# A change to a kernel

A Trainium2 kernel in raw Bass. Each change is traced through the code before it is run; then its result is given, and at the end why.

## The inputs

From the reference program:

~~~python
D_MODEL = 1024
BATCH = 1
SEQ = 128
DEPTH = 2
DEC_BATCH = 1
DEC_SEQ = 512
PAST_LEN = 128
GRID_W = 64
N_HEADS = 8
HEAD_DIM = 64
W_ATT = N_HEADS * HEAD_DIM
NA_ROWS = 8
NA_COLS = 16
NA_SPAN = 2 * NA_COLS
ROPE_BASE = 10000.0
Q_BLOCK = 128
W_CONV = 512
CONV_K = 31
W_POOL = 512
POOL_WINDOWS = (2, 4, 8, 16)
POOL_GROUP = W_POOL // len(POOL_WINDOWS)
W_SGU = 512
SGU_GROUPS = 4
SGU_GROUP_W = W_SGU // SGU_GROUPS
SGU_CHUNK = 128
N_BRANCH = 4
BRANCH_W = 512
N_EXPERTS = 16
EC_CAPACITY = 2
D_EXPERT = 1024
EPS = 1e-6
NEG_INF = -1e30
IN_SIZES = (W_ATT, W_ATT, W_ATT, 2 * W_CONV, W_POOL, W_SGU, W_SGU, N_BRANCH * D_MODEL)
D_IN = sum(IN_SIZES)
IN_SPLITS = tuple(int(s) for s in np.cumsum(IN_SIZES)[:-1])
kernel_name = "hybrid_diffusion_parallel_mixer_step"
_drawn_inputs = setup_inputs
def setup_inputs(seed: int = 0) -> dict:
    key = jax.random.key(seed)
    ks = iter(jax.random.split(key, 40))
    nrm = lambda shape, s: jax.random.normal(next(ks), shape, jnp.float32) * s
    D = D_MODEL
    return {
        'x_prompt': nrm((BATCH, SEQ, D), 1.0),
        'x_sample': nrm((DEC_BATCH, DEC_SEQ, D), 1.0),
        'cache_k': nrm((DEC_BATCH, DEPTH, N_HEADS, PAST_LEN, HEAD_DIM), 1.0),
        'cache_v': nrm((DEC_BATCH, DEPTH, N_HEADS, PAST_LEN, HEAD_DIM), 1.0),
        'c': nrm((DEC_BATCH, D), 1.0),
        'c_ctx': nrm((D,), 1.0),
        'w_ada': nrm((DEPTH, D, 6 * D), 0.5 * D ** -0.5),
        'b_ada': nrm((DEPTH, 6 * D), 0.02),
        'norm1_g': 1.0 + nrm((DEPTH, D), 0.02),
        'w_in': nrm((DEPTH, D, D_IN), D ** -0.5),
        'rpb': nrm((DEPTH, N_HEADS, 2 * NA_ROWS - 1, 2 * NA_COLS - 1), 0.1),
        'conv_w': nrm((DEPTH, CONV_K, W_CONV), CONV_K ** -0.5),
        'conv_b': nrm((DEPTH, W_CONV), 0.02),
        'conv_ln_g': 1.0 + nrm((DEPTH, W_CONV), 0.02),
        'conv_ln_b': nrm((DEPTH, W_CONV), 0.02),
        'pool_w': nrm((DEPTH, len(POOL_WINDOWS), POOL_GROUP, POOL_GROUP), POOL_GROUP ** -0.5),
        'pool_scale': 1.0 + nrm((DEPTH, W_POOL), 0.02),
        'sgu_ln_g': 1.0 + nrm((DEPTH, W_SGU), 0.02),
        'sgu_ln_b': nrm((DEPTH, W_SGU), 0.02),
        'sgu_w': nrm((DEPTH, SGU_GROUPS, SGU_CHUNK, SGU_CHUNK), SGU_CHUNK ** -0.5),
        'sgu_b': 1.0 + nrm((DEPTH, SGU_GROUPS, SGU_CHUNK), 0.02),
        'w_branch': nrm((DEPTH, N_BRANCH, BRANCH_W, D), BRANCH_W ** -0.5),
        'w_out': nrm((DEPTH, D, D), D ** -0.5),
        'norm2_g': 1.0 + nrm((DEPTH, D), 0.02),
        'w_router': nrm((DEPTH, D, N_EXPERTS), D ** -0.5),
        'w1': nrm((DEPTH, N_EXPERTS, D, D_EXPERT), D ** -0.5),
        'w3': nrm((DEPTH, N_EXPERTS, D, D_EXPERT), D ** -0.5),
        'w2': nrm((DEPTH, N_EXPERTS, D_EXPERT, D), D_EXPERT ** -0.5),
        'final_g': 1.0 + nrm((D,), 0.02),
    }
def setup_inputs(seed=0):
    import zlib
    import numpy as np
    out = dict(_drawn_inputs(seed))
    spreads = {}
    factors = {'cache_k': 3.915,
     'cache_v': 3.288,
     'norm1_g': 2.902,
     'rpb': 8.0,
     'conv_b': 7.116,
     'conv_ln_g': 8.0,
     'conv_ln_b': 21.395,
     'pool_scale': 8.0,
     'sgu_ln_g': 8.0,
     'sgu_ln_b': 8.0,
     'sgu_b': 8.0,
     'norm2_g': 6.863,
     'final_g': 7.448}
    for name, (base, spread) in spreads.items():
        noise = np.random.default_rng([zlib.crc32(name.encode()), seed]).standard_normal(out[name].shape)
        drawn = base * np.exp(spread * noise) if base else spread * noise
        out[name] = __import__('jax').numpy.asarray(drawn.astype(out[name].dtype))
    for name, factor in factors.items():
        out[name] = (out[name] * factor).astype(out[name].dtype)
    return out
~~~

## The kernel

This version passes the check below. Parts that the changes do not touch are left out, as marked.

~~~python
from contextlib import ExitStack
import numpy as np
import concourse.bass as bass
from concourse import mybir
F32 = mybir.dt.float32
U32 = mybir.dt.uint32
ALU = mybir.AluOpType
ACT = mybir.ActivationFunctionType
AX = mybir.AxisListType.X
P = 128
LAYERS = 2
D = 1024
KC = D // P
LAT, CTX = 512, 128
TOK = LAT + CTX
HALF = TOK // 2
TT = TOK // P
HEADS, HD = 8, 64
PAIRS = HEADS // 2
GRID_W, ROWS, COLS = 64, LAT // 64, 16
BW = 512
BC = BW // P
TAPS = 31
CPAD = TAPS // 2
CLEN = LAT + CPAD + CTX
CCTX = LAT + CPAD
PPAD = 8
PLEN = PPAD + LAT + PPAD + CTX + PPAD
# ... lines 29 to 35 left out
SLOTS = 3
# ... lines 37 to 41 left out
ADA_BLOCKS = 12
ADA_EARLY = (4, 4)
PHASES = ("conv0", "conv1", "pool", "u", "v", "q", "k", "val")
GATE_ORDER = (2, 3, 1, 0)
# ... lines 46 to 50 left out
for _l in range(LAYERS):
    TILES.append([])
    for _name in PHASES:
        _n = ada_phase(_l, _name)
# ... lines 55 to 59 left out
GATE_PAIRS = KC // 2 * 4
HK = KC // 2
for _l in range(LAYERS):
    _order = [("ada", _n) for _n in range(ADA_EARLY[0])] if _l == 0 else []
    for _name in PHASES:
        _n = ada_phase(_l, _name)
        _order += [(_name, 0)] if (_l, _name) != (0, "conv0") else []
        _order += [("ada", _n)] if _n is not None else []
    _order += [("sums", 0)] + [("pair", _p) for _p in range(GATE_PAIRS)]
    MIX_ORDER.append(_order + [("out", 0), ("out", 1)])
NEXT_ADA = [("ada", _n) for _n in range(ADA_EARLY[1])]
EXP_BLOCKS = 6
# ... lines 72 to 100 stand in the diff
    return l * -(-(EXP_BLOCKS * NE - SLOTS - (n - SLOTS) % STAGES) // STAGES) + (n - SLOTS) // STAGES
def blocks_of(i):
    return [2 * i, 2 * i + 1, None] if i < 2 else [FIRST_BLOCKS + 3 * (i - 2) + b for b in range(3)]
# ... lines 104 to 116 left out
PER_LAYER = dict(
    x_stored=16, x_back=16, params_in=16, cache_in=32, ffn_zeroed=32, pads_zero=1,
    tile_done=33, conv_sig=8, conv_in=8, pool_in=8, u_ready=4, zv_ready=5, q_in=8, k_in=8, v_in=8,
    conv_summed=1, conv_mean=1, conv_centred=8, conv_var=1, conv_norm=6, conv_ready=4,
# ... lines 121 to 127 stand in the diff
    y_done=32, y_copied=33, y_turned=33, y_scaled=34, ffn_in0=16, ffn_in1=16, ffn_turned=12, ffn_added=24, half_added=3)
def _layout(parts):
    at, out = 0, {}
# ... lines 131 to 134 left out
PAR, NPAR = _layout([("b_ada", 48), ("g1", KC), ("g2", KC), ("conv_b", BC), ("conv_g", BC),
# ... lines 136 to 144 left out
def step_kernel(nc, a):
    with ExitStack() as ctx:
# ... lines 147 to 150 left out
        ring = sb("ring", SLOTS * 4096)
# ... lines 152 to 154 left out
        region_b = sb("region_b", 3 * BC * TOK + BC * 656)
        region_r = sb("region_r", 7168)
        params = sb("params", NPAR)
# ... lines 158 to 165 left out
        PS = [ctx.enter_context(nc.psum_tensor(f"ps{i}", [P, 2, 512], F32)) for i in range(4)]
        def par(name, n):
            return params[:, PAR[name]:PAR[name] + n]
# ... lines 169 to 178 left out
        br_att = region_b[:, 0:2560].rearrange("p (c t) -> p c t", c=BC)
        br_pool = region_b[:, 2560:5120].rearrange("p (c t) -> p c t", c=BC)
        br_sgu = region_b[:, 5120:7680].rearrange("p (c t) -> p c t", c=BC)
        br_conv = region_b[:, 7680:7680 + BC * 656].rearrange("p (c t) -> p c t", c=BC)
# ... lines 183 to 199 left out
        ck = region_r[:, 4608:5120].rearrange("p (c t) -> p c t", c=PAIRS)
# ... lines 201 to 203 left out
        prob = sq[:, 0:2 * 448].rearrange("p (b s) -> p b s", b=2)
        prob_t = [[sig[:, TOK + c * P:TOK + (c + 1) * P] for c in range(4)],
                  [sq[:, 896 + c * P:896 + (c + 1) * P] for c in range(3)] + [sig[:, TOK + 512:TOK + 640]]]
# ... lines 207 to 212 stand in the diff
        def pair_weights(l, p):
            at = PAIR_SLOTS[l][p % 2] * 4096
            return ring[:, at:at + 2048].rearrange("p (k n) -> p k n", k=KC), \
                ring[:, at + 2048:at + 3072].rearrange("p (k n) -> p k n", k=BC)
        gv = region_x[:, 2560:5120].rearrange("p (t c) -> p t c", t=TT)
        mixed = region_x[:, 1920:2560]
        ctx_sq = sig[:, 128:128 + KC * CTX].rearrange("p (k t) -> p k t", k=KC)
# ... lines 220 to 223 left out
        merged = region_x[:, :].rearrange("p (k t) -> p k t", k=KC)
# ... lines 225 to 250 left out
        slot_loaded = [sem(f"slot_loaded{i}") for i in range(SLOTS)]
        slot_used = [sem(f"slot_used{i}") for i in range(SLOTS)]
# ... lines 253 to 260 left out
        names = """x_stored x_back params_in cache_in ffn_zeroed dve_step pool_step
            squared square_used norm_sum var_ready root_ready xr_ready h_ready hc_ready ada_rows ada_row_in ada_turned ada_part_in ada_half mod_sum mod_ready
            tile_done conv_sig conv_in pool_in u_ready zv_ready q_in k_in v_in
            pads_zero conv_summed conv_mean conv_centred conv_var conv_norm conv_ready
# ... lines 265 to 271 stand in the diff
            y_done y_copied y_turned y_scaled ffn_in0 ffn_in1 ffn_turned ffn_added half_added""".split()
        S = {n: sem(n) for n in names}
        block = ctx.enter_context(nc.Block())
        def linker(eng, own):
            n = {}
            def inc(ins, name=own, by=1):
                n[name] = n.get(name, 0) + by
                ins.then_inc(S[name], by)
                return n[name]
            def link(ins, name=own):
                eng.wait_ge(S[name], inc(ins, name))
            return link, inc
        def needs(eng, l):
            def need(name, n):
                eng.wait_ge(S[name], l * PER_LAYER[name] + n)
            return need
        @block.sync
        def _(sp):
            def load(n, src):
                s = SLOT_OF[n]
                sp.wait_ge(slot_used[s], FILL_OF[n] + 1)
                sp.dma_start(ring[:, s * 4096:s * 4096 + src.shape[1]], src).then_inc(slot_loaded[s], 16)
            for half in range(2):
                at = slice(half * KC * TOK // 2, (half + 1) * KC * TOK // 2)
                sp.dma_start(region_m[:, at], a["x0"][:, at]).then_inc(x_in[half], 16)
            for slot in range(SLOTS):
                sp.sem_inc(slot_used[slot], 1)
            for l in range(LAYERS):
# ... lines 300 to 305 left out
                def load_stage(n):
                    if n >= SLOTS + STAGES:
                        before = EXP_AT[l] + n - STAGES
                        sp.wait_ge(slot_loaded[SLOT_OF[before]], 16 * (FILL_OF[before] + 1))
                    at = (n - SLOTS) % STAGES
                    sp.dma_start(stage[at], expert_block(n)).then_inc(stage_in[at], 16)
                whole = 0
                for n, (name, p) in enumerate(MIX_ORDER[l]):
                    if name == "sums":
# ... lines 315 to 325 stand in the diff
                for n in range(SLOTS):
                    load(EXP_AT[l] + n, expert_block(n))
                need("h2_turned", TT)
                load_stage(SLOTS + 2)
                need("h2_stored", 16 * TT)
                for n in range(SLOTS + 3, EXP_BLOCKS * NE):
                    load_stage(n)
                last = EXP_AT[l] + EXP_BLOCKS * NE - 2
                sp.wait_ge(slot_loaded[SLOT_OF[last]], 16 * (FILL_OF[last] + 1))
                for half, each in enumerate((16 * (NE - 1), 16)):
                    sp.wait_ge(rows_added[half], (l + 1) * each)
                    sp.dma_start(ffn_tok[:, :, half * 512:(half + 1) * 512], a["ffn"][:, :, half * 512:(half + 1) * 512])\
                        .then_inc(S[f"ffn_in{half}"], 16)
# ... lines 339 to 344 left out
        def _(pe):
            pending = []
            def mm(*args, **kw):
                ins = pe.matmul(*args, **kw)
                if pending:
                    ins.then_inc(slot_used[pending.pop(0)], 1)
                return ins
            def weights(n, turns=0):
                s = SLOT_OF[n]
                pe.wait_ge(slot_loaded[s], 16 * (FILL_OF[n] + 1 + turns))
                return ring[:, s * 4096:(s + 1) * 4096].rearrange("p (k n) -> p k n", k=KC)
            def read(n):
                pending.append(SLOT_OF[n])
            def columns(split):
                return ((0, 0, HALF), (1, HALF, TOK)) if split == "half" else ((0, 0, LAT), (1, LAT, TOK))
# ... lines 360 to 363 left out
            def norm_sum(key):
                if key[0] == "mix":
                    pe.wait_ge(S["square_used"], ADD_AT[key] + KC - 1)
                    mm(PS[2][:, 0, :], ones, rstd[:, 0:LAT], start=True, stop=True).then_inc(S["norm_sum"], 1)
# ... lines 368 to 386 left out
            def layer(l):
                need = needs(pe, l)
                block_at = BLOCK_AT[l]
# ... lines 390 to 596 left out
                def after_gate(i):
                    if i <= 2:
                        turn_values() if i == 0 else mix_tokens(2 * i - 1)
                        return
                    if 4 <= i < len(units) + 4:
                        weigh_values(i - 4)
                    if i < len(units) + 3:
                        turn_probs(i - 3, 0)
                def after_branch(i):
                    if i < 2:
                        mix_tokens(2 * i)
                        return
                    if 3 <= i < len(units) + 3:
                        turn_probs(i - 3, 1)
                    if i < len(units) + 2:
                        scores(i - 2)
                def gate_step(bank, w, src, start):
                    for k in range(HK):
                        ins = (pe.matmul if k == HK - 1 else mm)(
# ... lines 616 to 682 stand in the diff
                for m in range(KC):
                    w = weights(block_at["out", m // 4])
                    if m >= 2:
                        need("x_mixed", m - 1)
                    for k in range(KC):
                        last = (pe.matmul if k == KC - 1 else mm)(
                            PS[m % 2][:, 0, :], w[:, k, (m % 4) * P:(m % 4 + 1) * P], merged[:, k, 0:LAT],
                            start=k == 0, stop=k == KC - 1)
                    last.then_inc(S["out_done"], 1)
                for m in range(KC):
# ... lines 693 to 699 left out
                    if m % 4 == 3:
                        last.then_inc(S["ctx_out_done"], 1)
# ... lines 702 to 776 left out
                def turn(*args):
                    ins = pe.transpose(*args)
# ... lines 779 to 866 left out
        def _(sc):
# ... lines 868 to 883 left out
            def modulate(l, norm, chunks=range(KC)):
                at = KC * NORM_AT["mix" if norm else "in", l]
                for k in chunks:
                    sc.wait_ge(S["mod_ready"], mods(l, norm, k))
                    sc.wait_ge(S["xr_ready"], at + k + 1)
                    if k < ACT_CHUNKS:
                        sc.activation(h[:, k, LAT:TOK], h[:, k, LAT:TOK], ACT.Identity, scale=msc[:, norm, k, 1:2],
                                      bias=mod3[:, 24 * norm + k, 1:2])
                    sc.activation(h[:, k, 0:LAT], h[:, k, 0:LAT], ACT.Identity, scale=msc[:, norm, k, 0:1],
                                  bias=mod3[:, 24 * norm + k, 0:1]).then_inc(S["h_ready"], 1)
# ... lines 894 to 902 left out
            def layer(l):
# ... lines 904 to 949 left out
                for g in range(BC):
                    ps = tile_of("pool", g)
                    sc.activation(zp[:, g, PPAD:PPAD + LAT], ps[:, 0, :], ACT.Copy).then_inc(S["pool_in"], 1)
                    sc.activation(zp[:, g, PCTX:PCTX + CTX], ps[:, 1, 0:CTX], ACT.Copy).then_inc(S["pool_in"], 1)
# ... lines 954 to 972 left out
                sc.activation(rstd[:, 0:CLEN], rstd[:, 0:CLEN], ACT.Sqrt).then_inc(S["root_ready"], 1)
                def pool_out(g):
                    need("poolw_done", g + 1)
                    for b, t0, t1 in ((0, 0, LAT), (1, LAT, TOK)):
                        sc.activation(br_pool[:, g, t0:t1], PS[3][:, b, 0:t1 - t0], ACT.Copy,
                                      scale=par("pool_scale", BC)[:, g:g + 1]).then_inc(S["pool_ready"], 1)
                def by_group(phase, m, dst, ctx_dst, scale, name):
                    ps = tile_of(phase, m)
                    sc.activation(group_major(dst), in_rows(ps[:, 0, :]), ACT.Copy, scale=scale).then_inc(S[name], 1)
                    sc.activation(ctx_dst, ps[:, 1, 0:CTX], ACT.Copy, scale=scale).then_inc(S[name], 1)
                    ada_between(phase, m)
                need("x_stored", 16)
                for m in range(PAIRS):
                    by_group("q", m, qs[:, m, 0:LAT], qs[:, m, LAT:TOK], HD ** -0.5, "q_in")
                    if m == 1:
# ... lines 988 to 996 stand in the diff
                for m in range(PAIRS):
                    by_group("val", m, vT[:, m, 0:LAT], vT[:, m, LAT:TOK], 1.0, "v_in")
                need("k_in", 2 * PAIRS)
                sc.dma_start(a["new_k"][l], kctx).then_inc(kv_stored, 16)
                units = attention_units()
                def exp_scores(u, hb):
                    need("s_ready", 2 * u + hb + 1)
                    lo = 320 if units[u][1] is None else 64
                    sc.activation(prob[:, hb, lo:448], prob[:, hb, lo:448], ACT.Exp,
                                  bias=nmax[:, hb:hb + 1], accum_out=rsum[:, hb:hb + 1]).then_inc(S["p_exp"], 1)
                def copy_turned(u, hb):
# ... lines 1008 to 1011 left out
                    if hb == 0:
                        sc.activation(sig[:, TOK:TOK + n * P], PS[2][:, 1, 0:n * P], ACT.Copy).then_inc(S["pt_ready"], 1)
                        return
                    if n == 4:
                        sc.activation(prob_t[1][3], PS[2][:, 1, 3 * P:4 * P], ACT.Copy)
                    n = min(n, 3)
                    sc.activation(sq[:, 896:896 + n * P], PS[2][:, 1, 0:n * P], ACT.Copy).then_inc(S["pt_ready"], 1)
                def copy_product(p, step, bank, m, half):
# ... lines 1020 to 1025 stand in the diff
                def exps(u):
                    if 0 <= u < len(units):
                        exp_scores(u, 0)
                        exp_scores(u, 1)
                def buffer_free(p, m):
                    if p == 0:
                        need("roped", 8) if m == 0 else need("sgu_norm", TT)
                    elif p <= 4:
                        need("br_read", 2 * p - 1 + m)
                    else:
# ... lines 1036 to 1061 stand in the diff
                    if n:
                        turned_probs(i - 2, 0)
                        turned_probs(i - 2, 1)
                        exps(i - 1)
                def square_context(part):
                    need("xc_mixed", part + 1)
                    sc.activation(ctx_sq[:, 4 * part:4 * part + 4, :], x[:, 4 * part:4 * part + 4, LAT:TOK],
                                  ACT.Square).then_inc(S["ctx_squared"], 1)
                def logit_rows_in(part):
                    need("logits", part)
                    b, t0, t1 = ((0, 0, LAT), (1, LAT, TOK))[part - 1]
                    sc.activation(logit_flat[:, t0:t1], PS[3][:, b, 0:t1 - t0], ACT.Copy).then_inc(S["logit_rows"], 1)
# ... lines 1074 to 1077 left out
                def affinities_in(part):
                    need("aff_turned", part)
                    b, t0, t1 = ((0, 0, LAT), (1, LAT, TOK))[part - 1]
                    sc.activation(affT[:, t0:t1], PS[2][0:NE, b, 0:t1 - t0], ACT.Copy).then_inc(S["aff_copied"], 1)
                def h_rows_out(t):
                    need("h2_turned", t + 1)
                    sc.activation(h_tok[:, t, :].rearrange("p (b d) -> p b d", b=2), PS[0][:, :, :],
                                  ACT.Copy).then_inc(S["h2_tok"], 1)
# ... lines 1086 to 1096 left out
                for k in range(KC):
# ... lines 1098 to 1101 left out
                    sc.activation(h[:, k, 0:LAT], h[:, k, 0:LAT], ACT.Identity, scale=msc[:, 1, k, 0:1],
                                  bias=mod3[:, 24 + k, 0:1]).then_inc(S["h_ready"], 1)
# ... lines 1104 to 1110 left out
                for k in range(4):
                    sc.activation(h[:, k, LAT:TOK], h[:, k, LAT:TOK], ACT.Identity, scale=msc[:, 1, k, 1:2],
                                  bias=mod3[:, 24 + k, 1:2]).then_inc(S["hc_act"], 1)
# ... lines 1114 to 1129 left out
                def scale_y(j):
                    e, half = divmod(j, 2)
# ... lines 1132 to 1136 left out
                    sc.activation(y_tok[:, half * 512:(half + 1) * 512], PS[3][0:CAP, 0, :], ACT.Copy,
                                  scale=slot_gate[:, e:e + 1]).then_inc(S["y_scaled"], 1)
# ... lines 1139 to 1164 left out
        def _(v):
# ... lines 1166 to 1198 left out
            def layer(l):
# ... lines 1200 to 1262 left out
                    link(v.tensor_tensor(gv[:, t, :], gv[:, t, :], par("sgu_g", BW), ALU.mult))
# ... lines 1264 to 1287 left out
                    link(v.tensor_tensor(br_sgu[:, g, :], br_sgu[:, g, :], mixed, ALU.mult), "sgu_ready")
# ... lines 1289 to 1304 left out
                def normed(u, hb):
# ... lines 1306 to 1308 left out
                    v.tensor_scalar(prob[:, hb, lo:448], prob[:, hb, lo:448], rinv[:, hb:hb + 1], None,
                                    ALU.mult).then_inc(S["p_norm"], 1)
                def attended(m):
                    need("o_done", 5 * (m + 1))
                    v.tensor_copy(in_rows(br_att[:, m, 0:LAT]), group_major(PS[3][:, 0, :])).then_inc(S["o_ready"], 1)
                    v.tensor_copy(br_att[:, m, LAT:TOK], PS[2][:, 0, 384:512]).then_inc(S["o_ready"], 1)
                def after_gate(i):
                    if 1 <= i <= 2:
                        gate_tokens(2 * i - 1)
                    if i >= 8 and i % 5 == 3:
                        attended((i - 8) // 5)
                def softmax_in(i):
                    if i < 2:
                        gate_tokens(2 * i)
                        return
                    u = i - 2
                    if u == 0:
                        need("prob_pad", 1)
                    if u < len(units):
                        for hb in range(2):
                            biased(u, hb)
                def softmax_out(i):
                    if 0 <= i - 2 < len(units):
                        for hb in range(2):
                            normed(i - 2, hb)
                def sum_products(p, step, copy, bank, m, half, op):
                    need("gate_step", 7 * p + step)
# ... lines 1336 to 1378 stand in the diff
                    need("ctx_out_done", part + 1)
                    for m in range(4 * part, 4 * part + 4):
                        last = v.scalar_tensor_tensor(x[:, m, LAT:TOK], PS[part][:, 1, m % 4 * P:(m % 4 + 1) * P],
                                                      mod3[:, 16 + m, 1:2], x[:, m, LAT:TOK], ALU.mult, ALU.add)
                    link(last, "xc_mixed")
# ... lines 1384 to 1395 left out
                for k in range(KC):
                    if k == 4:
                        mix_context(0)
                    v.tensor_tensor(h[:, k, 0:LAT], x[:, k, 0:LAT], rstd[:, 0:LAT], ALU.mult).then_inc(S["xr_ready"], 1)
                mix_context(1)
                need("ctx_norm_sum", 1)
                link(v.tensor_scalar(rstd[:, LAT:TOK], PS[2][:, 1, 0:CTX], 1.0 / D, EPS, ALU.mult, ALU.add), "ctx_var")
# ... lines 1403 to 1469 left out
                for i in range(HALVES):
                    e, half = divmod(i, 2)
# ... lines 1472 to 1518 left out
        def _(g):
# ... lines 1520 to 1540 left out
            def layer(l):
# ... lines 1542 to 1546 left out
                sums = list(range(0 if l == 0 else ADA_EARLY[l], ADA_BLOCKS))
# ... lines 1548 to 1558 left out
                for c in range(BC):
# ... lines 1560 to 1564 left out
                    src, width = zp[:, c, :], PLEN
                    for d in range(c + 1):
                        dst = (psum_a, psum_b)[d % 2]
                        width -= 1 << d
                        link(g.tensor_tensor(dst[:, 0:width], src[:, 0:width], src[:, 1 << d:(1 << d) + width], ALU.add))
                        src = dst
# ... lines 1571 to 1581 left out
                sums = BLOCK_AT[l]["sums", 0]
                left, right = slice(0, HALF), slice(HALF, TOK)
                g.wait_ge(slot_used[SUM_SLOT], FILL_OF[sums] + 1)
# ... lines 1585 to 1588 left out
                g.tensor_tensor(h_sums[:, 2], h_sums[:, 1], h_high[:, :, left], ALU.subtract)\
                    .then_inc(slot_loaded[SUM_SLOT], 16)
                def weight_sums(p):
                    at = BLOCK_AT[l]["pair", p]
                    g.wait_ge(slot_loaded[SLOT_OF[at]], 16 * (FILL_OF[at] + 1))
                    wg, _ = pair_weights(l, p)
                    w11, w12 = wg[:, 0:HK, 0:P], wg[:, HK:KC, 0:P]
                    w21, w22 = wg[:, 0:HK, P:2 * P], wg[:, HK:KC, P:2 * P]
                    sum1, sum2, sum4 = w_sums[l]
                    def free(step):
                        if p:
                            need("gate_step", 7 * (p - 1) + step)
                        elif step == 2:
                            need("poolw_done", BC)
                        else:
                            need("tile_done", 33)
                    free(2)
                    link(g.tensor_tensor(sum1, w21, w22, ALU.add), "sum_ready")
                    free(4)
                    link(g.tensor_tensor(sum2, sum1, w11, ALU.subtract), "sum_ready")
# ... lines 1609 to 1614 stand in the diff
                def build_bias(head):
                    if head:
                        need("bias_built", 3 * head)
                    g.dma_start(bias_w, a["bias"][l, head]).then_inc(bias_in, 16)
# ... lines 1619 to 1629 left out
                g.tensor_tensor(h_low[:, :, right], h_high[:, :, right], h_low[:, :, right], ALU.subtract)\
                    .then_inc(S["h_third"], 1)
                weight_sums(0)
                build_bias(0)
# ... lines 1634 to 1639 stand in the diff
                        build_bias(head + 1)
                for k in range(4, KC):
                    g.wait_ge(S["mod_ready"], mods(l, 1, k))
                    need("xc_norm", 1)
                    g.tensor_scalar(h[:, k, LAT:TOK], h[:, k, LAT:TOK], msc[:, 1, k, 1:2],
                                    mod3[:, 24 + k, 1:2], ALU.mult, ALU.add).then_inc(S["hc_pool"], 1)
# ... lines 1646 to 1662 left out
                def add_rows(j):
                    e, half = divmod(j, 2)
# ... lines 1665 to 1672 left out
                    g.indirect_dma_start(out=a["ffn_rows"], in_=y_tok[:, half * 512:(half + 1) * 512], in_offset=None,
                                         compute_op=ALU.add,
                                         out_offset=bass.IndirectOffsetOnAxis(ap=slot_half[:, j:j + 1], axis=0))\
                        .then_inc(rows_added[half], 16)
# ... lines 1677 to 1705 left out
def _constants():
    half, nf = HD // 2, HD // 4
# ... lines 1708 to 1748 left out
def kernel(**inputs):
# ... lines 1750 to 1752 left out
    L = LAYERS
# ... lines 1754 to 1760 left out
    at = {name: n for n, name in enumerate(PHASES)}
# ... lines 1762 to 1777 left out
    params = np.zeros((L, P, NPAR), np.float32)
# ... lines 1779 to 1797 left out
    bias = wide[:, :, at_row[:, :, None], at_col[:, None, :]]
# ... lines 1799 to 1826 left out
~~~

## The check

Each version is built for the chip and then run in the instruction-level simulator with its race detector on. The run must end, and the outputs must be finite and agree with the reference within bounds. A version can fail by a data race, a semaphore race, a deadlock, NaN or inf, wrong values, a read of memory that it has not written, or a refusal by the build. The simulator fills memory that was never written with NaN and refuses most reads of bytes that still belong to an earlier tile.

## Change 1, to the kernel above

~~~diff
--- before.py
+++ after.py
@@ -72,29 +72,29 @@
 FIRST_BLOCKS, LOOP_BLOCKS, LAST_BLOCKS = 4, 3 * (HALVES - 2), 2
 STAGES = 4
 SLOT_OF, FILL_OF, MIX_AT, EXP_AT, BLOCK_AT = [], [], [], [], [{}, {}]
-PAIR_SLOTS = [(0, 2), (2, 0)]
+PAIR_SLOTS = [(0, 2), (0, 2)]
 SUM_SLOT = 1
+ADA_SLOTS = (2, 1, 0, 2)
+EXP_SLOTS = [(0, 1, 2), (2, 1, 0)]
 def take(slot, l=None, block=None):
     if block:
         BLOCK_AT[l][block] = len(SLOT_OF)
     FILL_OF.append(SLOT_OF.count(slot))
     SLOT_OF.append(slot)
 for _l in range(LAYERS):
-    _first, _second = PAIR_SLOTS[_l]
-    _turns = ((0, 1, 2), (2, 1, 0))[_l]
     _before = MIX_ORDER[_l].index(("sums", 0))
     MIX_AT.append(len(SLOT_OF))
     for _n, _b in enumerate(MIX_ORDER[_l]):
         if _n < _before:
-            _slot = _turns[_n % SLOTS]
+            _slot = _n % SLOTS
         else:
-            _slot = SUM_SLOT if _b[0] == "sums" or _b == ("out", 1) else PAIR_SLOTS[_l][_b[1] % 2]
+            _slot = SUM_SLOT if _b[0] == "sums" or _b == ("out", 0) else PAIR_SLOTS[_l][0 if _b[0] == "out" else _b[1] % 2]
         take(_slot, _l, _b)
     for _n, _b in enumerate(NEXT_ADA if _l == 0 else []):
-        take((_second, _first, SUM_SLOT)[_n % SLOTS], 1, _b)
+        take(ADA_SLOTS[_n], 1, _b)
     EXP_AT.append(len(SLOT_OF))
     for _n in range(EXP_BLOCKS * NE):
-        take((_second, _first, SUM_SLOT)[_n % SLOTS])
+        take(EXP_SLOTS[_l][_n % SLOTS])
 def tile_count(phase, m):
     return sum(name != "ada" for name, _ in TILES[0][:TILE_AT[0][phase, m] + 1])
 def staged_before(l, n):
@@ -121,7 +121,7 @@
     pool_d=4, poolw_done=4, pool_ready=8, sgu_norm=5, sgu_mixed=4, sgu_ready=4, turned=8, roped=8,
     v_turned=5, v_tok=5, prob_pad=1, bias_built=24,
     s_done=20, s_ready=40, p_exp=40, p_norm=40, p_turned=40, pt_ready=40, o_done=20, o_ready=8,
-    h_third=1, sum_ready=64, gate_step=112, gate_copy=64, gate_sum=64, gate_sig=32, br_done=32, br_read=32, br_used=24, out_done=8, ctx_out_done=2, x_mixed=8, xc_mixed=2, ctx_squared=2, ctx_norm_sum=1, ctx_var=1, ctx_root=1, xc_norm=1, hc_act=4, hc_pool=4,
+    h_third=1, sum_ready=64, gate_step=112, gate_copy=64, gate_sum=64, gate_sig=32, br_done=8, br_terms=12, br_sums=48, br_step=84, br_copy=48, br_sum=48, br_read=32, br_used=24, out_done=8, ctx_out_done=2, x_mixed=8, xc_mixed=2, ctx_squared=2, ctx_norm_sum=1, ctx_var=1, ctx_root=1, xc_norm=1, hc_act=4, hc_pool=4,
     logits=2, logit_rows=2, logit_turned=2, logit_sub=2, aff_exp=2, aff_ready=2, aff_turned=2, aff_copied=2,
     best_found=1, best_turned=1, slot_ready=1, h2_turned=5, h2_tok=5, h2_stored=80,
     rows_turned=34, rows_split=32, xs_parked=32, xs_ready=32, a_done=32, b_done=32, b_used=32, sil_ready=32, act_ready=32,
@@ -207,6 +207,18 @@
         gate = [sig[:, 0:TOK], params[:, PAR["sgu_g"]:PAR["sgu_g"] + TOK]]
         h_sums = ring[:, SUM_SLOT * 4096:SUM_SLOT * 4096 + 3 * HK * HALF].rearrange("p (s k t) -> p s k t", s=3, k=HK)
         h_low, h_high = h[:, 0:HK, :], h[:, HK:KC, :]
+        BK = BC // 2
+        BANKS = [PS[b // 2][:, b % 2, :] for b in range(4)]
+        br_sums = ring[:, PAIR_SLOTS[0][0] * 4096 + 3072:PAIR_SLOTS[0][0] * 4096 + 3840].rearrange(
+            "p (s k n) -> p s k n", s=3, k=BK)
+        br_terms = region_b[:, 2560:4480].rearrange("p (s k t) -> p s k t", s=3, k=BK)
+        branch = [region_b[:, 4480:5120], params[:, PAR["sgu_g"] + TOK:PAR["sgu_g"] + 2 * TOK]]
+        branch_in = {0: br_att, 1: br_conv[:, :, 0:TOK], 2: br_pool, 3: br_sgu}
+        def gate_banks(p):
+            order = ((0, 1, 2, 3), (2, 3, 0, 1))[p % 2] if p < 4 else ((0, 1, 2, 3), (1, 0, 3, 2))[p % 2]
+            return [BANKS[b] for b in order]
+        def branch_banks(p):
+            return [BANKS[b] for b in ((2, 3, 1, 0), (3, 2, 0, 1))[p % 2]]
         w_sum1 = par("pool_w", BW).rearrange("p (k n) -> p k n", k=HK)
         w_sums = [[w_sum1] + [ring[:, _s[1] * 4096 + 3072 + b * 512:_s[1] * 4096 + 3072 + (b + 1) * 512]
                               .rearrange("p (k n) -> p k n", k=HK) for b in range(2)] for _s in PAIR_SLOTS]
@@ -265,7 +277,7 @@
             pool_d poolw_done pool_ready sgu_norm sgu_mixed sgu_ready turned roped
             v_turned v_tok prob_pad bias_built
             s_done s_ready p_exp p_norm p_turned pt_ready o_done o_ready
-            h_third sum_ready gate_step gate_copy gate_sum gate_sig br_done br_read br_used out_done ctx_out_done x_mixed xc_mixed ctx_squared ctx_norm_sum ctx_var ctx_root xc_norm hc_act hc_pool
+            h_third sum_ready gate_step gate_copy gate_sum gate_sig br_done br_terms br_sums br_step br_copy br_sum br_read br_used out_done ctx_out_done x_mixed xc_mixed ctx_squared ctx_norm_sum ctx_var ctx_root xc_norm hc_act hc_pool
             logits logit_rows logit_turned logit_sub aff_exp aff_ready aff_turned aff_copied
             best_found best_turned slot_ready h2_turned h2_tok h2_stored
             rows_turned rows_split xs_parked xs_ready a_done b_done b_used sil_ready act_ready
@@ -315,11 +327,13 @@
                         continue
                     load(MIX_AT[l] + n, a["w_pair"][l, p] if name == "pair" else a[f"w_mix{l}"][whole])
                     whole += name != "pair"
+                    if (name, p) == ("pair", 13):
+                        need("br_step", 56)
+                        load_stage(SLOTS + 1)
                     if (l, n) == (0, 0):
                         sp.dma_start(first_block, a["w_conv0"]).then_inc(first_in, 16)
-                need("br_done", 32)
+                need("br_read", 32)
                 load_stage(SLOTS)
-                load_stage(SLOTS + 1)
                 if l == 0:
                     for n, b in enumerate(NEXT_ADA):
                         load(BLOCK_AT[1][b], a["w_ada"][n])
@@ -616,67 +630,112 @@
                             bank[:, 0:HALF], w[:, k, :], src[:, k, :], start=start and k == 0, stop=k == HK - 1,
                             skip_group_check=not start)
                     ins.then_inc(S["gate_step"], 1)
-                def branch_tile(n, m, ps, wb, split):
-                    src = {0: br_att, 1: br_conv, 2: br_pool, 3: br_sgu}[n]
+                def branch_tile(m, ps, wb):
                     for k in range(BC):
-                        for b, t0, t1 in columns(split):
-                            rhs = src[:, k, CCTX:CLEN] if n == 1 and b else src[:, k, t0:t1]
+                        for b, t0, t1 in columns("half"):
                             last = (pe.matmul if (k, b) == (BC - 1, 1) else mm)(
-                                ps[:, b, 0:t1 - t0], wb[:, k, m % 2 * P:(m % 2 + 1) * P], rhs, start=k == 0, stop=k == BC - 1)
+                                ps[:, b, 0:t1 - t0], wb[:, k, m % 2 * P:(m % 2 + 1) * P], br_pool[:, k, t0:t1],
+                                start=k == 0, stop=k == BC - 1)
                     last.then_inc(S["br_done"], 1)
+                def branch_step(bank, w, src, start):
+                    for k in range(BK):
+                        ins = (pe.matmul if k == BK - 1 else mm)(
+                            bank[:, 0:HALF], w[:, k, :], src[:, k, :], start=start and k == 0, stop=k == BK - 1,
+                            skip_group_check=not start)
+                    ins.then_inc(S["br_step"], 1)
+                def branch_pair(p, wb):
+                    n, i, j = GATE_ORDER[p // 4], 2 * p, p - 4
+                    a_bank, c_bank, b_bank, d_bank = branch_banks(p)
+                    low, high = branch_in[n][:, 0:BK, :], branch_in[n][:, BK:BC, :]
+                    w11, w12 = wb[:, 0:BK, 0:P], wb[:, BK:BC, 0:P]
+                    w21, w22 = wb[:, 0:BK, P:2 * P], wb[:, BK:BC, P:2 * P]
+                    term = 4 * (p // 4 - 1)
+                    need("gate_sum", 4 * p + 1)
+                    branch_step(a_bank, w11, low[:, :, left], True)
+                    need("gate_copy", 4 * p + 4)
+                    need("br_terms", term + 1)
+                    need("br_sums", 4 * j + 1)
+                    branch_step(c_bank, br_sums[:, 0], br_terms[:, 0], True)
+                    need("gate_sum", 4 * p + 2)
+                    branch_step(b_bank, w12, high[:, :, left], True)
+                    if n:
+                        after_gate(i + 1)
+                    need("br_copy", 4 * j + 1)
+                    need("br_terms", term + 2)
+                    need("br_sums", 4 * j + 2)
+                    branch_step(a_bank, br_sums[:, 1], br_terms[:, 1], False)
+                    need("gate_sum", 4 * p + 4)
+                    need("br_terms", term + 3)
+                    branch_step(d_bank, w22, br_terms[:, 2], True)
+                    need("br_copy", 4 * j + 2)
+                    need("br_sums", 4 * j + 4)
+                    branch_step(c_bank, br_sums[:, 2], high[:, :, right], False)
+                    if n:
+                        after_branch(i + 1)
+                    need("br_copy", 4 * j + 3)
+                    need("br_terms", term + 4)
+                    branch_step(a_bank, w21, low[:, :, right], False)
                 sums = block_at["sums", 0]
                 left, right = slice(0, HALF), slice(HALF, TOK)
                 for p in range(GATE_PAIRS):
                     n, i = GATE_ORDER[p // 4], 2 * p
                     weights(block_at["pair", p])
                     wg, wb = pair_weights(l, p)
-                    split = "group" if n == 1 else "half"
-                    now, other = PS[p % 2], PS[1 - p % 2]
+                    a_bank, c_bank, b_bank, d_bank = gate_banks(p)
                     w11, w12 = wg[:, 0:HK, 0:P], wg[:, HK:KC, 0:P]
                     w21, w22 = wg[:, 0:HK, P:2 * P], wg[:, HK:KC, P:2 * P]
                     sum1, sum2, sum4 = w_sums[l]
-                    if p:
+                    if p > 4:
+                        need("br_sum", 4 * (p - 5) + 1)
+                    elif p:
                         need("br_read", 2 * p - 1)
                     else:
                         need("v_in", 2 * PAIRS - 2)
-                    gate_step(now[:, 0, :], w11, h_low[:, :, left], True)
+                    gate_step(a_bank, w11, h_low[:, :, left], True)
                     if not p:
                         pe.wait_ge(slot_loaded[SUM_SLOT], 16 * (FILL_OF[sums] + 1))
                     need("sum_ready", 4 * p + 1)
-                    gate_step(now[:, 1, :], sum1, h_sums[:, 0], True)
-                    if p:
+                    if p > 4:
+                        need("br_copy", 4 * (p - 5) + 4)
+                    gate_step(c_bank, sum1, h_sums[:, 0], True)
+                    if p > 4:
+                        need("br_sum", 4 * (p - 5) + 2)
+                    elif p:
                         need("br_read", 2 * p)
                     else:
                         need("v_in", 2 * PAIRS)
-                    gate_step(other[:, 0, :], w12, h_high[:, :, left], True)
+                    gate_step(b_bank, w12, h_high[:, :, left], True)
                     if n:
                         after_gate(i)
                     need("gate_copy", 4 * p + 1)
                     need("sum_ready", 4 * p + 2)
-                    gate_step(now[:, 0, :], sum2, h_sums[:, 1], False)
-                    gate_step(other[:, 1, :], w22, h_sums[:, 2], True)
+                    gate_step(a_bank, sum2, h_sums[:, 1], False)
+                    if p > 4:
+                        need("br_sum", 4 * (p - 5) + 4)
+                    gate_step(d_bank, w22, h_sums[:, 2], True)
                     if p == GATE_PAIRS - 1:
                         read(sums)
                     need("gate_copy", 4 * p + 2)
                     need("sum_ready", 4 * p + 4)
-                    gate_step(now[:, 1, :], sum4, h_high[:, :, right], False)
+                    gate_step(c_bank, sum4, h_high[:, :, right], False)
                     if n:
                         after_branch(i)
                     need("gate_copy", 4 * p + 3)
                     if not p:
                         need("h_third", 1)
-                    gate_step(now[:, 0, :], w21, h_low[:, :, right], False)
+                    gate_step(a_bank, w21, h_low[:, :, right], False)
                     if p % 4 == 0:
                         need(*{0: ("o_ready", 2 * PAIRS), 1: ("conv_ready", BC),
                                2: ("pool_ready", 2 * BC), 3: ("sgu_ready", BC)}[n])
-                    need("gate_sum", 4 * p + 1)
-                    need("gate_copy", 4 * p + 4)
-                    branch_tile(n, i, other, wb, split)
-                    if n:
+                    if p >= 4:
+                        branch_pair(p, wb)
+                    else:
+                        need("gate_sum", 4 * p + 1)
+                        need("gate_copy", 4 * p + 4)
+                        branch_tile(i, PS[1 - p % 2], wb)
                         after_gate(i + 1)
-                    need("gate_sum", 4 * p + 4)
-                    branch_tile(n, i + 1, now, wb, split)
-                    if n:
+                        need("gate_sum", 4 * p + 4)
+                        branch_tile(i + 1, PS[p % 2], wb)
                         after_branch(i + 1)
                     read(block_at["pair", p])
                 need("br_used", 3 * KC)
@@ -988,9 +1047,11 @@
                         root(3 * l + 2, vroot)
                         for c in range(BC):
                             need("conv_norm", 2 + c + 1)
-                            sc.activation(br_conv[:, c, 0:CLEN], br_conv[:, c, 0:CLEN], ACT.Silu,
-                                          scale=par("conv_g", BC)[:, c:c + 1],
-                                          bias=par("conv_beta", BC)[:, c:c + 1]).then_inc(S["conv_ready"], 1)
+                            for t0, at, n in ((0, 0, LAT), (LAT, CCTX, CTX)):
+                                last = sc.activation(br_conv[:, c, t0:t0 + n], br_conv[:, c, at:at + n], ACT.Silu,
+                                                     scale=par("conv_g", BC)[:, c:c + 1],
+                                                     bias=par("conv_beta", BC)[:, c:c + 1])
+                            last.then_inc(S["conv_ready"], 1)
                     pool_out(m)
                 for m in range(PAIRS):
                     by_group("k", m, k_rot[:, m, :], kctx[:, m, :], 1.0, "k_in")
@@ -1020,6 +1081,13 @@
                     need("gate_step", 7 * p + step)
                     sc.activation(gate[m][:, half * HALF:(half + 1) * HALF], bank[:, 0:HALF], ACT.Copy)\
                         .then_inc(S["gate_copy"], 1)
+                def branch_copy(p, step, bank, m, half):
+                    j = p - 4
+                    need("br_step", 7 * j + step)
+                    if j:
+                        need("br_read", 2 * p + m - 1)
+                    sc.activation(branch[m][:, half * HALF:(half + 1) * HALF], bank[:, 0:HALF], ACT.Copy)\
+                        .then_inc(S["br_copy"], 1)
                 def turned_probs(u, hb):
                     if 0 <= u < len(units):
                         copy_turned(u, hb)
@@ -1036,26 +1104,39 @@
                         need("br_used", 2 * (p - 4) - 1 + m)
                 for p in range(GATE_PAIRS):
                     n, i = GATE_ORDER[p // 4], 2 * p
-                    now, other = PS[p % 2], PS[1 - p % 2]
+                    a_bank, c_bank, _, d_bank = gate_banks(p)
                     if (n, p % 4) == (0, 0):
                         need("o_done", len(units))
                         sc.wait_ge(kv_stored, l * 32 + 32)
                         need("x_stored", 16)
                         sc.dma_start(region_m[:, :], a["x_store"]).then_inc(S["x_back"], 16)
                     buffer_free(p, 0)
-                    copy_product(p, 1, now[:, 0, :], 0, 0)
+                    copy_product(p, 1, a_bank, 0, 0)
                     buffer_free(p, 1)
-                    copy_product(p, 2, now[:, 1, :], 1, 1)
+                    copy_product(p, 2, c_bank, 1, 1)
                     if n:
                         turned_probs(i - 3, 0)
-                    copy_product(p, 4, now[:, 0, :], 0, 1)
-                    copy_product(p, 5, other[:, 1, :], 1, 0)
+                    copy_product(p, 4, a_bank, 0, 1)
+                    copy_product(p, 5, d_bank, 1, 0)
                     if n:
                         turned_probs(i - 3, 1)
                         exps(i - 2)
+                    if p >= 4:
+                        a_bank, c_bank, _, d_bank = branch_banks(p)
+                        branch_copy(p, 1, a_bank, 0, 0)
+                        branch_copy(p, 2, c_bank, 1, 1)
                     for m in range(2):
                         need("gate_sum", 4 * p + 2 * (m + 1))
                         sc.activation(gate[m], gate[m], ACT.Sigmoid).then_inc(S["gate_sig"], 1)
+                    if p >= 4:
+                        if n:
+                            turned_probs(i - 2, 0)
+                        branch_copy(p, 4, a_bank, 0, 1)
+                        branch_copy(p, 5, d_bank, 1, 0)
+                        if n:
+                            turned_probs(i - 2, 1)
+                            exps(i - 1)
+                        continue
                     if p == 0:
                         need("v_tok", TT)
                         sc.dma_start(a["new_v"][l], val[:, 4, :]).then_inc(kv_stored, 16)
@@ -1336,43 +1417,54 @@
                     need("gate_copy", 4 * p + copy)
                     dst = gate[m][:, half * HALF:(half + 1) * HALF]
                     link(v.tensor_tensor(dst, bank[:, 0:HALF], dst, op), "gate_sum")
+                def sum_branches(p, step, copy, bank, m, half, op):
+                    j = p - 4
+                    need("br_step", 7 * j + step)
+                    need("br_copy", 4 * j + copy)
+                    dst = branch[m][:, half * HALF:(half + 1) * HALF]
+                    link(v.tensor_tensor(dst, bank[:, 0:HALF], dst, op), "br_sum")
                 def weigh_gate(p, m):
-                    i = 2 * p + m
-                    ps, n = PS[(p + 1 + m) % 2], GATE_ORDER[p // 4]
-                    need("gate_sig", i + 1)
-                    need("br_done", i + 1)
-                    dst = merged[:, i, :] if p < 4 else gate[m]
-                    if n == 1:
-                        link(v.tensor_tensor(dst[:, 0:LAT], ps[:, 0, :], gate[m][:, 0:LAT], ALU.mult))
-                        link(v.tensor_tensor(dst[:, LAT:TOK], ps[:, 1, 0:CTX], gate[m][:, LAT:TOK], ALU.mult), "br_read")
-                    else:
-                        link(v.tensor_tensor(dst.rearrange("p (b t) -> p b t", b=2), ps[:, :, 0:HALF],
-                                             gate[m].rearrange("p (b t) -> p b t", b=2), ALU.mult), "br_read")
-                def merge(p, m):
+                    need("gate_sig", 2 * p + m + 1)
                     if p >= 4:
+                        link(v.tensor_tensor(gate[m], branch[m], gate[m], ALU.mult), "br_read")
                         at = merged[:, (2 * p + m) % KC, :]
                         link(v.tensor_tensor(at, at, gate[m], ALU.add), "br_used")
+                        return
+                    ps = PS[(p + 1 + m) % 2]
+                    need("br_done", 2 * p + m + 1)
+                    link(v.tensor_tensor(merged[:, 2 * p + m, :].rearrange("p (b t) -> p b t", b=2), ps[:, :, 0:HALF],
+                                         gate[m].rearrange("p (b t) -> p b t", b=2), ALU.mult), "br_read")
                 for p in range(GATE_PAIRS):
                     n, i = GATE_ORDER[p // 4], 2 * p
-                    now, other = PS[p % 2], PS[1 - p % 2]
-                    sum_products(p, 3, 1, other[:, 0, :], 0, 0, ALU.add)
+                    a_bank, c_bank, b_bank, _ = gate_banks(p)
+                    sum_products(p, 3, 1, b_bank, 0, 0, ALU.add)
                     if n:
                         after_gate(i)
-                    sum_products(p, 6, 3, now[:, 1, :], 0, 1, ALU.add)
+                    sum_products(p, 6, 3, c_bank, 0, 1, ALU.add)
                     if n:
                         softmax_in(i)
-                    sum_products(p, 7, 2, now[:, 0, :], 1, 1, ALU.add)
-                    sum_products(p, 7, 4, now[:, 0, :], 1, 0, ALU.subtract)
+                    sum_products(p, 7, 2, a_bank, 1, 1, ALU.add)
+                    sum_products(p, 7, 4, a_bank, 1, 0, ALU.subtract)
                     if n:
                         softmax_out(i)
-                    weigh_gate(p, 0)
-                    merge(p, 0)
+                    if p < 4:
+                        weigh_gate(p, 0)
+                        after_gate(i + 1)
+                        weigh_gate(p, 1)
+                        softmax_in(i + 1)
+                        softmax_out(i + 1)
+                        continue
+                    a_bank, c_bank, b_bank, _ = branch_banks(p)
+                    sum_branches(p, 3, 1, b_bank, 0, 0, ALU.add)
                     if n:
                         after_gate(i + 1)
-                    weigh_gate(p, 1)
+                    sum_branches(p, 6, 3, c_bank, 0, 1, ALU.add)
+                    weigh_gate(p, 0)
                     if n:
                         softmax_in(i + 1)
-                    merge(p, 1)
+                    sum_branches(p, 7, 2, a_bank, 1, 1, ALU.add)
+                    sum_branches(p, 7, 4, a_bank, 1, 0, ALU.subtract)
+                    weigh_gate(p, 1)
                     if n:
                         softmax_out(i + 1)
                 def mix_context(part):
@@ -1609,6 +1701,38 @@
                     link(g.tensor_tensor(w21, w11, w21, ALU.subtract), "sum_ready")
                     free(6)
                     link(g.tensor_tensor(sum4, w12, sum2, ALU.subtract), "sum_ready")
+                def branch_terms(p):
+                    n, old = GATE_ORDER[p // 4], 7 * (p - 4)
+                    need(*{0: ("o_ready", 2 * PAIRS), 1: ("conv_ready", BC), 3: ("sgu_ready", BC)}[n])
+                    low, high = branch_in[n][:, 0:BK, :], branch_in[n][:, BK:BC, :]
+                    def free(step):
+                        if p > 4:
+                            need("br_step", old - 7 + step)
+                        else:
+                            need("br_read", 8)
+                    free(2)
+                    link(g.tensor_tensor(br_terms[:, 0], low[:, :, right], low[:, :, left], ALU.subtract), "br_terms")
+                    free(4)
+                    link(g.tensor_tensor(br_terms[:, 1], high[:, :, right], br_terms[:, 0], ALU.subtract), "br_terms")
+                    free(5)
+                    link(g.tensor_tensor(br_terms[:, 2], br_terms[:, 1], high[:, :, left], ALU.subtract), "br_terms")
+                    link(g.tensor_tensor(low[:, :, right], high[:, :, right], low[:, :, right], ALU.subtract), "br_terms")
+                def branch_sums(p):
+                    at = BLOCK_AT[l]["pair", p]
+                    g.wait_ge(slot_loaded[SLOT_OF[at]], 16 * (FILL_OF[at] + 1))
+                    _, wb = pair_weights(l, p)
+                    w11, w12 = wb[:, 0:BK, 0:P], wb[:, BK:BC, 0:P]
+                    w21, w22 = wb[:, 0:BK, P:2 * P], wb[:, BK:BC, P:2 * P]
+                    def free(step):
+                        if p > 4:
+                            need("br_step", 7 * (p - 5) + step)
+                    free(2)
+                    link(g.tensor_tensor(br_sums[:, 0], w21, w22, ALU.add), "br_sums")
+                    free(4)
+                    link(g.tensor_tensor(br_sums[:, 1], br_sums[:, 0], w11, ALU.subtract), "br_sums")
+                    link(g.tensor_tensor(w21, w11, w21, ALU.subtract), "br_sums")
+                    free(6)
+                    link(g.tensor_tensor(br_sums[:, 2], w12, br_sums[:, 1], ALU.subtract), "br_sums")
                 need("conv_norm", 2 + BC)
                 g.memset(prob[:, :, 0:64], 0.0).then_inc(S["prob_pad"], 1)
                 mask = con("mask", 96).rearrange("p (v s) -> p v s", v=3)
@@ -1634,6 +1758,10 @@
                 build_bias(1)
                 for p in range(1, GATE_PAIRS):
                     weight_sums(p)
+                    if p >= 4 and p % 4 == 0:
+                        branch_terms(p)
+                    if p >= 4:
+                        branch_sums(p)
                     if p in (3, 6, 8):
                         head = 2 * (3, 6, 8).index(p) + 2
                         build_bias(head)
~~~

### Trace

1. The hunks, in order.
- Tables: `PAIR_SLOTS` becomes (0, 2) for both layers. ("out", 0) moves to `SUM_SLOT` = 1 and ("out", 1) to slot 0. `ADA_SLOTS` and `EXP_SLOTS` are new.
- `PER_LAYER` and names: `br_done=8`, plus `br_terms`, `br_sums`, `br_step`, `br_copy`, `br_sum`.
- Views: `br_sums` at slot 0 columns 3072:3840, `br_terms` at region_b 2560:4480, `branch[0]` at 4480:5120, `branch[1]` in params, and the bank orders.
- SP: `load_stage(SLOTS + 1)` moves to pair 13 behind `br_step` 56; stage 0 waits for `br_read` 32.
- PE: `branch_pair` takes seven half-size products for p ≥ 4.
- ScalarE: conv SiLU in two pieces that compact the context; `branch_copy`; a new order.
- VectorE: `sum_branches`, a new `weigh_gate`, `merge` folded in.
- GpSimd: `branch_terms` and `branch_sums`.

2. Counts. Pairs 4 to 15 are 12 pairs. Seven steps give 84 = `br_step`. Four copies, four sums and four weight sums each give 48. Three groups of four terms give 12. `br_done` is two for each of pairs 0 to 3, so 8. `br_read` stays at 32 and `br_used` at 24. All agree.

3. PSUM banks. At p=4 the gate's a, c, b, d are banks 0, 1, 2, 3 and the branch's are 2, 3, 1, 0.
- Branch a enters bank 2 after `gate_sum` 4p+1, which read gate b.
- Branch c enters bank 3 after `gate_copy` 4p+4, which read gate d.
- Branch b enters bank 1 after `gate_sum` 4p+2.
- Branch d enters bank 0 after `gate_sum` 4p+4.

At p=5 the gate order is 1, 0, 3, 2. The waits are `br_sum` 1, `br_copy` 4, `br_sum` 2 and `br_sum` 4, for the old branch b, d, c and a. Pair 4 follows `br_read` 7 and 8, which read PS[0] and PS[1] of pair 3. Pair 15 repeats the odd order. Each bank has one open group, so the Trainium skill's PSUM warning that a `first_mm` clears a whole bank's bits harms no partial sum here.

4. Do the engines wait on each other in a cycle? In `branch_pair`, step 4 needs `br_copy` 4j+1, which ScalarE issues after step 1. Step 5 needs `gate_sum` 4p+4, which VectorE reaches before any branch sum. `scores(i - 1)` is issued after step 6; VectorE runs `softmax_in(i + 1)` after `weigh_gate(p, 0)`, which needs step 6 only, and its sums of step 7 follow. ScalarE's `turned_probs(i - 2, 0)` matches PE's `turn_probs(i - 2, 0)` inside `after_gate(i + 1)`, before step 4. No cycle shows.

5. `br_terms`. The first write overlays `br_pool` after `br_read` 8, so pairs 0 to 3 have consumed it. At p=8, `old` = 28 and `free(2)` asks for `br_step` 23, pair 7's step 2, the last reader of term 0. `free(4)` and `free(5)` ask for 25 and 26, the readers of terms 1 and 2. The in-place write of `low[:, :, right]` follows term 0 through `link`, and PE's step 7 waits for term+4. Closed.

6. `branch` buffers. `branch_copy` at p=5, m=0 waits for `br_read` 9, VectorE's read of `branch[0]` at pair 4. At m=1 it waits for 10. The layout of params past `sgu_g` is left out; the copy follows `sgu_ready` through PE's wait at p=4, and nothing printed contradicts it.

7. Conv SiLU. The second piece reads 527:655 and writes 512:640, a shift of 15 downward with the source ahead of the destination. The first piece covers 0:512, disjoint from the second. `conv_ready` rises only on the second, on the same in-order engine. Closed as far as the code shows.

8. SP at pair 13: after issuing that load it waits for `br_step` 56, the end of pair 11. Pair 12 was loaded earlier, and pair 14's slot needs pair 12 read, later anyway. No hang.

9. Ring slots against `br_sums`. Pair loads are 3072 wide (2048 + 1024), so pairs in slot 0 leave 3072:3840 alone. Which loads into slot 0 are wider? The out weights are read as `ring[:, s * 4096:(s + 1) * 4096]` with k up to 7, so an out block covers 4096 columns, the bytes of `br_sums` included. ("out", 1) now goes to slot 0.

Pair 14 is in slot 0 and pair 15 in slot 2, but `br_sums` is one buffer in slot 0 for every pair. When may ("out", 1) be loaded? `load` waits for `slot_used[0] >= FILL_OF[n] + 1`. With the initial `sem_inc`, that is met when pair 14's `read` is popped. `read(block_at["pair", 14])` is appended after pair 14's branch, and the first `mm` of pair 15's first gate step pops it.

10. Does SP's order hold it back longer? Before it stands ("out", 0) in slot 1. That load waits for the release of sums: `if p == GATE_PAIRS - 1: read(sums)` after gate step 5, popped by the first `mm` of gate step 6 of pair 15. SP then goes straight to ("out", 1), whose wait is already met. The loop's only other wait is for pair 13.

So the DMA writing slot 0 columns 0:4096 may start during pair 15's gate step 6. Still ahead are gate step 7 and branch steps 2, 4 and 6, which read `br_sums[:, 0]`, `[:, 1]` and `[:, 2]`. `branch_sums(15)` on GpSimd waits for slot 2's load and for `br_step` 72, 74 and 76, all of pair 14, and signals `br_sums`; SP never waits on `br_sums`, nor on pair 15's `br_step`. Nothing orders the DMA's write with GpSimd's writes or with PE's reads.

Could transfer time hide it? ("out", 0) moves 2 MiB first, but the Trainium skill's DMA page gives completion semaphores as the ordering an author has, not queue position or duration. The pair is unordered in both layers.

11. Neighbouring case: `w_sums` sits in slot 2's tail, with pair 15 itself in slot 2. The next full-width load there waits for pair 15's release, after its last use. Only `br_sums` is exposed.

12. Weighing. Banks, terms, branch buffers and counts close. The load of ("out", 1) over `br_sums` during pair 15 is unordered on every schedule, first in layer 0. A detector that follows semaphores should report it before any value is compared; overwritten weight sums would be a later symptom. The forecast is a data race in SBUF.

Verdict before the run: it fails with a data race (chance of passing: 5 in 100).

### Result

The version failed with a data race.

~~~text
RaceCondition: Single-core race (core 0)
WRITE(ring) without proper synchronization with prior op READ(ring) which is PE instruction #1675, but this WRITE is only synchronized with PE instructions through #1665. The current op is SDMA packets on HWDGE queue of SP (qSPDynamicHW) engines 0,1,2,3,4,5,6,7,8,9,10,11,12,13,14,15 (#40 on engine 0).
Prior Instruction I-2908 :  PE Matmult wait:S[br_sums]>=45 out=[dt.float32@ps1_set:[[1024, 128], [1, 320]]] in=[dt.float32@region_b_set+2560:[[10304, 128], [1, 320]], dt.float32@ring_set+3072:[[12288, 128], [1, 128]]] start_tensor_calc=True stop_tensor_calc=False tile_size=(128, 128) tile_position=(0, 0) 
Current Instruction I-133 :  SP DMACopy wait:S[slot_used0]>=16 out=[dt.float32@ring_set:[[12288, 128], [1, 4096]]] in=[dt.float32@in_w_mix0_set+10485760:[[4096, 128], [1, 4096]]] queue=qSPDynamicHW mode=Copy oob_is_err=True cce_op=AluOpType.bypass single_packet=False ant_dge_precooked=True  update:S[slot_loaded0]+=16
~~~

## Trying a fix

Steps 9 and 10 found this fault. The DMA waiting for `slot_used0` 16 is ("out", 1); PE #1675, waiting for `br_sums` 45, is pair 15's branch step 2 at ring column 3072. Its load must follow `br_step` 83, the last read of `br_sums`.

~~~diff
--- before.py
+++ after.py
@@ -326,4 +326,6 @@
                     if name == "sums":
                         continue
+                    if (name, p) == ("out", 1):
+                        need("br_step", 83)
                     load(MIX_AT[l] + n, a["w_pair"][l, p] if name == "pair" else a[f"w_mix{l}"][whole])
                     whole += name != "pair"
~~~

Pair 15 has j = 11, so 7 * 11 + 6 = 83 marks the end of step 6, after all three `br_sums` reads and, through PE's waits, GpSimd's writes. PE needs no further load to get there, so no cycle arises, and `need` offsets the count in layer 1. The risk left is a fault hidden behind this one: the early stage load, whose region is not printed, or the new slot tables for the ada and expert blocks. Chance of passing: 85 in 100.

The patched version passed the check.

The run confirms that the wait for `br_step` 83 removes the race in both layers, and that neither feared second fault fails the check. The patched version was not run on a chip. It cures the fault, since the wait stands before the one load that overwrites `br_sums`. It gives up that load's overlap with pair 15 from gate step 6 to branch step 6. Holding back pair 14's `read` on PE would be another place.

## Why change 1 failed

A slot may be refilled only after the last use of everything the refill covers. The Trainium skill's DMA page gives the rule for a DMA that depends on an earlier DMA: a completion semaphore orders them, not queue position.

Before the change, the only buffer in the printed code that all pairs shared in the tail of a pair slot was the second and third sums of `w_sums`, in the slot of pair 15, so the last pair's release covered it.

A chip could be harmed: the DMA may replace weight sums before the PE reads them.

The trace in hindsight. The forecast of the trace was right, and steps 9 and 10 decided it by the real cause.

Step 4 is false in "which needs step 6 only": `weigh_gate(p, 0)` also waits on `gate_sig` 2p+1, and the sum before it on `br_copy` 4j+3. The finding of no cycle survives, because neither waits for anything that VectorE does after `weigh_gate(p, 0)`.

Step 11 is loose in "`w_sums` sits in slot 2's tail": `sum2` and `sum4` do, but `w_sum1` lies in params at `pool_w`. Its finding stands, because a ring load does not touch params.

Step 6 rested on the left-out params layout. The pass of the patched version settles that the doubts about banks, terms, branch buffers and deadlock raise no error in the simulator. The failing run stopped in layer 0, so the race of layer 1 was never shown by itself.

To carry over. When a change puts a buffer that outlives the loaded block in the tail of a ring slot, check whether a later load's width reaches the tail. If it does, that load must follow the last use of the buffer, through the slot's release or through another wait, and not just the last use of the block loaded there.
